# A change to a kernel

A Trainium2 kernel in Tile. Each change is traced through the code before it is run; then its result is given, and at the end why.

## The inputs

From the reference program:

~~~python
D_MODEL = 1024
BATCH = 1
SEQ = 1024
DEPTH = 1
HEAD_DIM = 64
ATTN_HEADS_PER_GROUP = 8
DILATED_GROUPS = ((128, 1), (512, 4), (2048, 16))
N_GROUPS = 3
ATTN_WIDTH = ATTN_HEADS_PER_GROUP * HEAD_DIM
N_ATTN_HEADS = N_GROUPS * ATTN_HEADS_PER_GROUP
QBLOCK = 128
N_BUCKETS = 32
MAX_DISTANCE = 2048
RWKV_HEADS = 8
RWKV_HEAD_SIZE = 64
RWKV_WIDTH = RWKV_HEADS * RWKV_HEAD_SIZE
DECAY_LORA = 64
AAA_LORA = 64
GN_EPS = 64e-5
RMS_EPS = 1e-6
QKV_COLS = 3 * N_GROUPS * ATTN_WIDTH
OFF_ATTN_GATE = QKV_COLS
OFF_RWKV = OFF_ATTN_GATE + ATTN_WIDTH
RWKV_SHIFT_COLS = 3 * RWKV_WIDTH + DECAY_LORA + AAA_LORA
OFF_RWKV_GATE = OFF_RWKV + RWKV_SHIFT_COLS
OFF_MERGE = OFF_RWKV_GATE + RWKV_WIDTH
IN_COLS = OFF_MERGE + 2 * D_MODEL
DEPTH_2 = 2
N_A_LAYERS = DEPTH_2 // 2
N_B_LAYERS = DEPTH_2 - N_A_LAYERS
CHUNK = 128
A_WIDTH = 2 * D_MODEL
A_GROUPS = 8
A_GROUP_CH = A_WIDTH // A_GROUPS
N_Q_HEADS = D_MODEL // HEAD_DIM
N_KV_HEADS = 4
Q_PER_KV = N_Q_HEADS // N_KV_HEADS
def setup_inputs(seed=0):
    out = dict(first_inputs(seed))
    for name, value in second_inputs(seed + 1).items():
        if name != "x":
            out[name + "_2"] = value
    return out
def setup_inputs(seed=0):
    import zlib
    import numpy as np
    out = dict(_drawn_inputs(seed))
    spreads = {}
    factors = {'rwkv_ln_b': 5.25, 'a_ln_g_2': 2.926, 'a_ln_b_2': 6.997}
    for name, (base, spread) in spreads.items():
        noise = np.random.default_rng([zlib.crc32(name.encode()), seed]).standard_normal(out[name].shape)
        drawn = base * np.exp(spread * noise) if base else spread * noise
        out[name] = __import__('jax').numpy.asarray(drawn.astype(out[name].dtype))
    for name, factor in factors.items():
        out[name] = (out[name] * factor).astype(out[name].dtype)
    return out
~~~

## The kernel

This version passes the check below. Parts that the changes do not touch are left out, as marked.

~~~python
import math
from contextlib import ExitStack
import numpy as np
import concourse.bass as bass
import concourse.tile as tile
from concourse import mybir
F32 = mybir.dt.float32
F32R = mybir.dt.float32r
I32 = mybir.dt.int32
AF = mybir.ActivationFunctionType
ALU = mybir.AluOpType
AX = mybir.AxisListType
PSUM = bass.MemoryType.PSUM
DRAM = bass.MemoryType.DRAM
T = 1024
D = 1024
NEG = -1.0e30
DECAY = 0.5 * math.exp(-0.5)
DILATIONS = (1, 4, 16)
STEPS = 128
NG_LATE = 5
C_ID, C_TRI, C_MASK, C_ONES, C_I2, C_HS, C_CAU, C_IB = 0, 128, 256, 384, 512, 576, 640, 768
C_END = 1024
def t5_bucket(dist):
    d = np.maximum(np.asarray(dist), 0)
    ratio = np.log(np.maximum(d, 1).astype(np.float32) / 16) / np.float32(math.log(2048 / 16))
    large = 16 + (ratio * 16).astype(np.int32)
    large = np.minimum(large, 31)
    return np.where(d < 16, d, large).astype(np.int32)
# ... lines 30 to 62 left out
    def __init__(self, wait=2):
        self.gens = []
        self.wait = wait
        self.left = 0
    def add(self, g):
        self.gens.append(g)
    def tick(self):
        if self.left > 0:
            self.left -= 1
            return
        w = self.step()
        self.left = (w or self.wait) - 1
    def step(self):
        while self.gens:
            try:
                return next(self.gens[0]) or self.wait
            except StopIteration:
                self.gens.pop(0)
        return 0
class Bag:
    def __init__(self):
        self.gens = []
    def add(self, g):
        self.gens.append([0, g])
    def tick(self):
        for e in list(self.gens):
            if e[0] > 0:
                e[0] -= 1
            else:
                self.advance(e)
    def advance(self, e):
        try:
            e[0] = (next(e[1]) or 2) - 1
        except StopIteration:
            self.gens.remove(e)
    def step(self):
        if self.gens:
            self.advance(self.gens[0])
        return 0
class Core:
    def __init__(self, tc, I, out):
        self.tc, self.nc, self.I, self.out = tc, tc.nc, I, out
        self.lanes = []
        self.jit = None
        self.ticks = 0
        self.late = []
        self.mms = 0
    def s2(self, name, dtype=F32, parts=128):
        t = self.S2.tile([parts, 512], dtype, tag="s2", name=name)
        return t
    def s4(self, name, dtype=F32, parts=128):
        t = self.S4.tile([parts, 1024], dtype, tag="s4", name=name)
        return t
    def bank(self, name="pb"):
        t = self.pb.tile([128, 512], F32, tag="b", name=name)
        return t
    def store(self, dst, src, n=4):
        self.late.append([n, dst, src])
    def flush(self):
        for _, dst, src in self.late:
            self.nc.sync.dma_start(dst, src)
        self.late = []
    def tick(self):
        self.ticks += 1
        for e in self.late:
            e[0] -= 1
        while self.late and self.late[0][0] <= 0:
            _, dst, src = self.late.pop(0)
            self.nc.sync.dma_start(dst, src)
        self.w_step()
        for ln in list(self.lanes):
            ln.tick()
        if self.jit is not None:
            self.jit()
    def drain(self, *lanes):
        while any(ln.gens for ln in lanes):
            for ln in lanes:
                ln.step()
    NRAW = 2
    def w_setup(self, pieces):
        self.pieces = pieces
        self.wr, self.wh = {}, {}
        self.w_dma, self.w_split, self.w_half = 0, 0, 0
        self.w_live = {}
        self.w_cap = {"f": 2, "t": 4, "k": 3, "k4": 4}
    def w_load(self):
        i = self.w_dma
        ap, kind, gain = self.pieces[i]
        t = self.s4("wraw")
        a, b = ap.shape[1], ap.shape[2]
        self.nc.sync.dma_start(t.rearrange("p (a b) -> p a b", a=a), ap)
        self.wr[i] = (t, a, b)
        self.w_dma += 1
# ... lines 156 to 159 left out
        _, kind, gain = self.pieces[i]
# ... lines 161 to 167 left out
        his, los, _, _ = self.wh[i]
# ... lines 169 to 178 left out
    def w_can_load(self):
        return self.w_dma < len(self.pieces) and self.w_dma - self.NRAW < self.w_split
    def w_can_split(self):
        if self.w_split >= self.w_dma:
            return False
        kind = self.pieces[self.w_split][1]
        return self.w_half > 0 or self.w_live.get(kind, 0) < self.w_cap[kind]
    def w_step(self):
        while self.w_can_load():
            self.w_load()
        if self.w_can_split():
            self.w_split_half()
    def w_get(self, i):
        while self.w_split <= i:
            while self.w_can_load():
                self.w_load()
            assert self.w_can_split(), (i, self.w_split, self.w_live)
            self.w_split_half()
        his, los, a, b = self.wh[i]
        m = a // 2
        def at(k):
            s = slice((k % m) * b, (k % m) * b + b)
            return his[k // m][:, s], los[k // m][:, s]
        return at
    def w_free(self, i):
        del self.wh[i]
        self.w_live[self.pieces[i][1]] -= 1
    def mm(self, ps, KT, op, after=None):
        nc = self.nc
        n, last = 0, 3 * KT - 1
        for k in range(KT):
            lh, ll, rh, rl = op(k)
            for a, b in ((lh, rh), (lh, rl), (ll, rh)):
                nc.tensor.matmul(ps, lhsT=a, rhs=b, start=(n == 0), stop=(n == last))
                n += 1
                if n % 4 == 0 and n <= last:
                    self.tick()
            if after is not None:
                after(k)
    def group(self, i, act, KT, half, evac, off=0):
        w = self.w_get(i)
        ps = self.pd.tile([128, 512], F32, tag="pd", name="pd")
        def op(k):
            wh, wl = w(k)
            ah, al = act(k, half)
            return wh[:, off:off + 128], wl[:, off:off + 128], ah, al
        self.mm(ps, KT, op)
        evac(ps, half)
        self.tick()
    def group_t(self, i0, act, KT, tt, evac, after=None, free=False):
        ps = self.pd.tile([128, 512], F32, tag="pd", name="pd")
        def op(k):
            wh, wl = self.w_get(i0 + k // 2)(k % 2)
            ah, al = act(k, tt)
            return ah, al, wh, wl
        def aft(k):
            if free and k % 2:
                self.w_free(i0 + k // 2)
            if after is not None:
                after(k)
# ... lines 239 to 241 left out
    def rsqrt(self, pool, x, out=None, n=3):
        nc = self.nc
        shp = list(x.shape)
        y = pool.tile(shp, F32, tag="nt_0", name="nt_0")
        nc.vector.tensor_scalar(out=y.bitcast(I32), in0=x.bitcast(I32), scalar1=-0.5, scalar2=1597463007.0,
                                op0=ALU.mult, op1=ALU.add)
        for i in range(n):
            a = pool.tile(shp, F32, tag="nt_a", name="nt_a")
            nc.vector.tensor_tensor(out=a, in0=y, in1=y, op=ALU.mult)
            b = pool.tile(shp, F32, tag="nt_b", name="nt_b")
            nc.vector.scalar_tensor_tensor(out=b, in0=a, scalar=-0.5, in1=x, op0=ALU.mult, op1=ALU.mult)
            y2 = out if out is not None and i == n - 1 else pool.tile(shp, F32, tag="nt_y", name="nt_y")
# ... lines 254 to 256 left out
    def rms(self, ss, out=None):
        ms = self.sm.tile(list(ss.shape), F32, tag="ms", name="ms")
        self.nc.vector.tensor_scalar(out=ms, in0=ss, scalar1=1.0 / D, scalar2=1e-6, op0=ALU.mult, op1=ALU.add)
        return self.rsqrt(self.sm, ms, out)
    def a8(self, name, dtype=F32R):
        t = self.A.tile([128, 4, 512], dtype, tag="a8", name=name)
        return t
    @staticmethod
    def act_views(hi, lo):
        def f(k, half):
            return hi[half, k // 4][:, k % 4, :], lo[half, k // 4][:, k % 4, :]
        def t(k, tt):
            s = slice((tt % 4) * 128, (tt % 4) * 128 + 128)
            return hi[tt // 4, k // 4][:, k % 4, s], lo[tt // 4, k // 4][:, k % 4, s]
        return f, t
# ... lines 272 to 286 left out
class Rwkv(Core):
    S4_LIM = 13
    def load_params(self):
        nc, I = self.nc, self.I
        def col(name, n):
            t = self.const.tile([128, n], F32, name="p_" + name)
            src = I[name]
            if name == "rwkv_r_k":
                src = src.rearrange("o h d -> o (h d)")
            nc.sync.dma_start(t, src.rearrange("o (c p) -> p (o c)", p=128))
            return t
        def fix(name, src, a, b):
            t = self.const.tile([128, src.shape[1]], F32, name=name)
            nc.gpsimd.tensor_scalar(out=t, in0=src, scalar1=a, scalar2=b, op0=ALU.mult, op1=ALU.add)
            return t
# ... lines 302 to 312 left out
    def rw_setup(self):
        nc, I = self.nc, self.I
# ... lines 315 to 321 left out
        for i in range(2):
# ... lines 323 to 325 left out
            ks = self.const.tile([128, 4, 2, 2], F32, name=f"KS{i}")
# ... lines 327 to 332 left out
        self.OR = self.dram.tile([4, 128, T], F32, name="OR")
# ... lines 334 to 338 left out
    def rw_lanes(self):
        return [self.lane_b, self.lane_i, self.lane_f]
    def rw_pump(self, cond):
        while not cond():
            for ln in self.rw_lanes():
                ln.step()
    def rw_add(self, p):
        self.lane_f.add(self.rw_front(p, 0))
        self.lane_f.add(self.rw_front(p, 1))
    def f4(self, name):
        while self.n4 + self.inv_need >= self.S4_LIM:
            yield 1
        self.n4 += 1
        t = self.s4(name)
        return t
    def shift_evac(self, dst, mcol, after=None):
        nc = self.nc
        carry = self.sm.tile([128, 1], F32, tag="carry", name="carry")
        def evac(ps, half):
            s = slice(512 * half, 512 * half + 512)
            m, om = self.mix[:, mcol:mcol + 1], self.omix[:, mcol:mcol + 1]
            A = self.s2("shA")
# ... lines 361 to 373 left out
    def rw_front(self, p, hf):
# ... lines 375 to 380 left out
        GAM, KS, TT = self.GAM, self.KS[par], self.TT[par]
        K = self.K
# ... lines 383 to 408 left out
        AR = ARt.rearrange("p (c a e t) -> p c a e t", a=2, e=2, t=64)
        BKt = yield from self.f4("BK")
        BK = BKt.rearrange("p (c x) -> p c x", x=256)
# ... lines 412 to 421 left out
        gC = self.sm.tile([128, 8], F32, tag="gC", name="gC", bufs=4)
# ... lines 423 to 441 left out
        for e in range(2):
            o = 0 if e else 64
            km = self.sm.tile([128, 4, 2], F32, tag="km", name="km")
            nc.vector.tensor_scalar(out=km[o:o + 64], in0=n2[o:o + 64, :, e, :], scalar1=1e-24, scalar2=None, op0=ALU.max)
            kr = self.sm.tile([128, 4, 2], F32, tag="kr", name="kr")
# ... lines 447 to 456 left out
        UV = UVt.rearrange("p (c e h d) -> p c e h d", c=4, e=2, h=2)
# ... lines 458 to 471 left out
        BS = BSt.rearrange("p (c e h d) -> p c e h d", c=4, e=2, h=2)
# ... lines 473 to 484 left out
        GA_ = GAt.rearrange("p (e c h t) -> p e c h t", e=2, c=4, h=2)
        GR_ = GRt.rearrange("p (e c h t) -> p e c h t", e=2, c=4, h=2)
# ... lines 487 to 524 left out
    def rw_inv(self, p, hf, d):
        nc = self.nc
        TT = self.TT[hf]
        GA_ = d["GA"]
        Gt = self.s2("Gd")
        Gd = Gt[:, 0:256].rearrange("p (n t) -> p n t", t=32)
        TN = Gt[:, 256:512].rearrange("p (n t) -> p n t", t=32)
# ... lines 532 to 540 left out
        X = Xt[:, 0:256].rearrange("p (a b) -> p a b", b=32)
# ... lines 542 to 544 left out
        U = Ut.rearrange("p (a b) -> p a b", b=32)
# ... lines 546 to 566 left out
    def rw_back(self, p, hf, d):
# ... lines 568 to 570 left out
        K = self.K
# ... lines 572 to 575 left out
        ps = pp()
# ... lines 577 to 584 left out
        Z = Zt[:, 0:256].rearrange("p (c h t) -> p c h t", c=4, h=2)
# ... lines 586 to 588 left out
        ps = pp()
# ... lines 590 to 619 left out
        NT = NTt.rearrange("p (c e t) -> p e c t", e=2, t=64)
# ... lines 621 to 640 left out
        S = self.S
        ps = pp()
        pS = ps.rearrange("p (c t) -> p c t", t=64)
        for c in range(8):
# ... lines 645 to 652 left out
            for h in range(2):
                hs = slice(64 * h, 64 * h + 64)
                nc.tensor.matmul(pS[hs, c, :], lhsT=BS[:, c // 2, c % 2, h, :], rhs=UV[:, c // 2, c % 2, h, :],
                                 start=True, stop=False)
            for h in range(2):
                hs = slice(64 * h, 64 * h + 64)
                nc.tensor.matmul(pS[hs, c, :], lhsT=NT[hs, c % 2, c // 2, :], rhs=S[hs, c, :], start=False, stop=True)
            nc.vector.tensor_scalar(out=nxt, in0=pS[:, c, :], scalar1=gC[:, c:c + 1], scalar2=None, op0=ALU.mult)
            yield 1
        yt = self.s2("yd")
        yd = yt.rearrange("p (c h d) -> p c h d", c=4, h=2)
        mu = self.sm.tile([128, 2, 4], F32, tag="gmu", name="gmu")
        for h in range(2):
            ps = pp()
            pY = ps[:, 0:256].rearrange("p (c d) -> p c d", d=64)
            hs = slice(64 * h, 64 * h + 64)
            for c in range(4):
                for e in range(2):
                    nc.tensor.matmul(pY[64 * e:64 * e + 64, c, :], lhsT=Rv[:, c, e, h, :], rhs=UV[:, c, e, h, :],
                                     start=True, stop=False)
                for e in range(2):
                    nc.tensor.matmul(pY[64 * e:64 * e + 64, c, :], lhsT=Rp[hs, e, c, :], rhs=S[hs, 2 * c + e, :],
                                     start=False, stop=True)
            sm = self.sm.tile([128, 4], F32, tag="gsum", name="gsum")
            nc.vector.tensor_reduce(out=sm, in_=pY, axis=AX.X, op=ALU.add)
# ... lines 678 to 685 left out
        vs = self.sm.tile([128, 4, 2], F32, tag="gvs", name="gvs")
        nc.vector.tensor_reduce(out=vs, in_=ysq, axis=AX.X, op=ALU.add)
        var = self.sm.tile([128, 4, 2], F32, tag="gvar", name="gvar")
# ... lines 689 to 692 left out
        ps = pp()
# ... lines 694 to 696 left out
        nc.scalar.activation(out=o1, in_=ps, func=AF.Identity, scale=self.ln_w[:, p:p + 1], bias=self.ln_b[:, p:p + 1])
        nc.gpsimd.tensor_tensor(out=o1, in0=o1, in1=bv, op=ALU.add)
        self.store(self.OR[p][:, 512 * hf:512 * hf + 512], o1, 6)
        yield
class Attn(Rwkv):
    def att_setup(self):
        self.pipe, self.to_norm, self.depth, self.pace = [], [], 1, (4, 4)
        self.att_O = {}
        self.SD = self.dram.tile([4, 3, 2, 2, T], F32, name="SD")
        self.WD = self.dram.tile([4, 3, 2, T], F32, name="WD")
        self.OA = self.dram.tile([4, 128, T], F32, name="OA")
        self.lane_a, self.lane_m = Lane(2), Lane(4)
    def att_bias(self):
        nc, I = self.nc, self.I
        hot = self.s4("hot")
        nc.sync.dma_start(hot[0:33, 0:768], I["const_hot"].rearrange("b g e -> b (g e)"))
        F = self.s4("Fb")
        tab = self.s2("tab")
        nc.gpsimd.memset(tab[32:33, 0:24], NEG)
        nc.sync.dma_start(tab[0:32, 0:24], I["rel_bias"])
        yield 6
        FD = self.FD = self.dram.tile([3, 8, 64, 256], F32, name="FD")
        for g in range(3):
            ps = self.bank()
            nc.tensor.matmul(ps[0:8, 0:256], lhsT=tab[0:33, 8 * g:8 * g + 8], rhs=hot[0:33, 256 * g:256 * g + 256],
                             start=True, stop=True)
            nc.vector.tensor_copy(out=F[0:8, 256 * g:256 * g + 256], in_=ps[0:8, 0:256])
            yield 1
# ... lines 725 to 727 left out
    def att_bias_load(self):
        nc, FD = self.nc, self.FD
        base = FD[0, 0, 0:1, :]
        self.BT = []
        for g in range(3):
            t = self.s4("BT")
            b = t[:, 0:768].rearrange("p (n k) -> p n k", n=4)
            for h in range(2):
                src = bass.AP(tensor=base.tensor, offset=base.offset + 16384 * (8 * g + h) + 63,
                              ap=[[255, 64], [32768, 4], [1, 192]])
                nc.sync.dma_start(b[64 * h:64 * h + 64], src)
            self.BT.append(b)
    @staticmethod
    def perm(t, dil):
        return t.rearrange("p (r l) -> p l r", r=dil)
    def att_evac(self, dst, dil, scale):
        nc = self.nc
        def evac(ps, half):
            n = 512 // dil
            if dil == 1:
                o, i = dst[:, 512 * half:512 * half + 512], ps
            else:
                o = self.perm(dst, dil)[:, n * half:n * half + n, :]
                i = ps.rearrange("p (l r) -> p l r", r=dil)
            if half == 0 or scale is not None:
                nc.scalar.activation(out=o, in_=i, func=AF.Copy, scale=1.0 if scale is None else scale)
            else:
                nc.vector.tensor_copy(out=o, in_=i)
        return evac
    def att_v(self, u):
        nc = self.nc
        Vt = self.s4("V")
        V = Vt.rearrange("p (i c) -> p i c", i=8)
        u["V"] = [(V, 0), (V, 64)]
        for q in range(2):
            ps = self.bank()
            for j in range(4):
                i = 4 * q + j
# ... lines 766 to 769 left out
            else:
                nc.scalar.copy(out=V[:, 4 * q:4 * q + 4, :], in_=pv)
            yield
    def att_Q(self, u, b):
        nc = self.nc
        q, k, L = u["q"], u["k"], u["L"]
        ps = self.bank()
        nks, cols = [], []
        for s in range(2):
            sb = 2 * b + s
            nk = 64 * (min((64 * sb % L) // 64, 2) + 1)
            end = 192 * (s + 1) if L > 64 or s == 0 else 256
            nks.append(nk)
            cols.append(slice(end - nk, end))
            for h in range(2):
                hs = slice(64 * h, 64 * h + 64)
                nc.tensor.matmul(ps[hs, cols[s]], lhsT=q[hs, 64 * sb:64 * sb + 64],
                                 rhs=k[hs, 64 * sb + 64 - nk:64 * sb + 64], start=True, stop=True)
        return dict(u=u, b=b, ps=ps, nk=nks, cols=cols)
    def att_S(self, it):
        nc = self.nc
        u, b, ps, nks, cols = it["u"], it["b"], it.pop("ps"), it["nk"], it["cols"]
        BT, ST = u["bias"], u["ST"]
        sb = slice(2 * b, 2 * b + 2)
        Sx = self.s2("Sx")
        Pt = it["P"] = self.s2("P")
        for s in range(2):
            nc.vector.tensor_tensor_reduce(out=Sx[:, cols[s]], in0=ps[:, cols[s]], in1=BT[:, 192 - nks[s]:192], scale=-1.0,
                                           scalar=3.0e38, op0=ALU.add, op1=ALU.min, accum_out=ST[:, 0, 2 * b + s:2 * b + s + 1])
        if "nsink" in u:
            nc.vector.tensor_scalar(out=ST[:, 0, sb], in0=ST[:, 0, sb], scalar1=u["nsink"], scalar2=None, op0=ALU.min)
        for s in range(2):
            nc.scalar.activation(out=Pt[:, cols[s]], in_=Sx[:, cols[s]], func=AF.Exp, scale=-1.0,
                                 bias=ST[:, 0, 2 * b + s:2 * b + s + 1], accum_out=ST[:, 1, 2 * b + s:2 * b + s + 1])
        self.att_norm()
        if "nsink" in u:
            es = self.sm.tile([128, 2], F32, tag="es", name="es", bufs=3)
            nc.scalar.activation(out=es, in_=ST[:, 0, sb], func=AF.Exp, bias=u["sink"])
            it["es"] = es
            self.to_norm.append(it)
    def att_norm(self):
        nc = self.nc
        while self.to_norm:
            it = self.to_norm.pop()
            es, b = it["es"], it["b"]
            nc.vector.tensor_tensor(out=es, in0=es, in1=it["u"]["ST"][:, 1, 2 * b:2 * b + 2], op=ALU.add)
            rd = self.sm.tile([128, 2], F32, tag="rd", name="rd", bufs=3)
            nc.vector.reciprocal(out=rd, in_=es)
            for s, c in enumerate(it["cols"]):
                nc.vector.tensor_scalar(out=it["P"][:, c], in0=it["P"][:, c], scalar1=rd[:, s:s + 1], scalar2=None, op0=ALU.mult)
    def att_B(self, it):
        nc = self.nc
        Pt, nk = it["P"], it["nk"]
        ps = self.bank()
        PT = self.s2("PT")
        it["PT"] = PT
        tr = lambda x, m=128: nc.tensor.transpose(ps[0:m, 128 * x:128 * x + 128], Pt[:, 128 * x:128 * x + m], self.ident)
        if nk == [64, 128]:
            tr(1, 64)
            tr(2)
            nc.scalar.copy(out=PT[0:64, 128:256], in_=ps[0:64, 128:256])
            nc.scalar.copy(out=PT[:, 256:384], in_=ps[:, 256:384])
        elif nk == [64, 64]:
            tr(1)
            nc.vector.tensor_copy(out=PT[:, 128:256], in_=ps[:, 128:256])
        else:
            tr(0)
            tr(1)
            tr(2)
            nc.scalar.copy(out=PT[:, 0:384], in_=ps[:, 0:384])
    def att_C(self, it):
        nc = self.nc
        u, b, PT, nk = it["u"], it["b"], it["PT"], it["nk"]
        if b == 0:
            u["O"] = [self.bank("psO"), self.bank("psO")]
        lo, hi, full = slice(0, 64), slice(64, 128), slice(0, 128)
        if nk == [64, 64]:
            plan = [[(1, lo, b)], [(1, hi, b)]]
        else:
            plan = [[(1, lo, b)], [(2, full, b)]]
            if nk[0] == 192:
                plan = [[(0, full, b - 1), (1, lo, b)], [(2, full, b), (1, hi, b - 1)]]
        for s in range(2):
            n = len(plan[s])
            for i, (blk, rows, vt) in enumerate(plan[s]):
                for h in range(2):
                    V, c = u["V"][h]
                    nc.tensor.matmul(u["O"][s][64 * h:64 * h + 64, 64 * b:64 * b + 64], lhsT=V[rows, vt, c:c + 64],
                                     rhs=PT[rows, 128 * blk + 64 * h:128 * blk + 64 * h + 64], start=(i == 0), stop=(i == n - 1))
        if b == 7:
            Og = self.s4("Og")
            Ov = Og.rearrange("p (b s q) -> p s b q", b=8, s=2)
            for s in range(2):
                src = u["O"][s].rearrange("p (b q) -> p b q", q=64)
                if s:
                    nc.vector.tensor_copy(out=Ov[:, s], in_=src)
                else:
                    nc.scalar.copy(out=Ov[:, s], in_=src)
            u["end"](u, Og)
    def att_end1(self, u, Og):
        nc = self.nc
        p, g = u["p"], u["g"]
        self.att_O.setdefault(p, {})[g] = Og
        ps = self.bank()
        nc.tensor.transpose(ps[0:32, 0:128], u["STt"], self.ident)
        stt = self.s2("stt")
        nc.vector.tensor_copy(out=stt[0:32, 0:128], in_=ps[0:32, 0:128])
        for ms in range(2):
            self.store(self.SD[p, g, ms].rearrange("h (s q) -> s h q", q=64),
                       stt[16 * ms:16 * ms + 16, 0:128].rearrange("s (h q) -> s h q", h=2), 3)
        if g == 2:
            self.lane_m.add(self.att_merge(p))
    def att_begin(self):
        while self.lane_i.gens or self.lane_b.gens:
            yield 1
        self.att_bias_load()
        yield 6
    def att_unit(self, u):
        if "bias" not in u:
            u["bias"] = self.BT[u["g"]][:, u["p"], :]
        t = self.sm.tile([128, 32], F32, tag="ST", name="ST", bufs=3)
        u["STt"] = t
        u["ST"] = t.rearrange("p (m s) -> p m s", m=2)
        for b in range(8):
            if len(self.pipe) > self.depth:
                self.att_C(self.pipe.pop(0))
            it = self.att_Q(u, b)
            if len(self.pipe) >= self.depth:
                self.att_B(self.pipe[-self.depth])
            self.att_S(it)
            self.pipe.append(it)
            yield self.pace[b % 2]
    def att_flush(self):
        self.att_norm()
        while self.pipe:
            if "PT" in self.pipe[0]:
                self.att_C(self.pipe.pop(0))
            rest = [it for it in self.pipe if "PT" not in it]
            if rest:
                self.att_B(rest[0])
            yield self.pace[0]
    def att_merge(self, p):
# ... lines 912 to 917 left out
        SD = self.SD[p]
# ... lines 919 to 927 left out
        for g in (1, 2):
            dil = DILATIONS[g]
            nc.gpsimd.tensor_copy(out=nat[:, :, g, :].rearrange("p m (l r) -> p m l r", r=dil),
                                  in_=raw[:, :, g, :].rearrange("p m (r l) -> p m l r", r=dil))
        nc.gpsimd.tensor_copy(out=nat[:, :, 0, :], in_=raw[:, :, 0, :])
        yield 4
        wt, wst = self.s2("mw"), self.s2("mws")
# ... lines 935 to 951 left out
        O = self.att_O.pop(p)
        for g in range(3):
# ... lines 954 to 958 left out
            if g == 0:
                nc.gpsimd.tensor_tensor(out=O[0], in0=O[0], in1=Wb, op=ALU.mult)
            else:
                wv = Wb.rearrange("p (l r) -> p l r", r=dil)
                nc.gpsimd.tensor_tensor(out=wv, in0=self.perm(O[g], dil), in1=wv, op=ALU.mult)
                nc.gpsimd.tensor_tensor(out=O[0], in0=O[0], in1=Wb, op=ALU.add)
            yield 3
        if p < 3:
# ... lines 967 to 972 left out
class Kernel(Attn):
    def setup(self, es):
        tc, nc, I = self.tc, self.nc, self.I
        P = lambda n, b, **k: es.enter_context(tc.tile_pool(name=n, bufs=b, **k))
# ... lines 977 to 985 left out
        self.K = self.const.tile([128, C_END], F32, name="K")
        self.ident = self.K[:, C_ID:C_ID + 128]
        dt = lambda name, shape: self.dram.tile(shape, F32, name=name)
        self.SZR, self.SZA = dt("SZR", [4, 128, T]), dt("SZA", [4, 128, T])
        self.GT = dt("GT", [16, 128, T])
        by_half = lambda name, n: [dt(f"{name}{h}", [n, 128, 512]) for h in range(2)]
        self.Y = by_half("Y", 16)
        self.X1, self.X2 = dt("X1", [T, D]), dt("X2", [T, D])
        self.lane_n = Bag()
        self.att_done = set()
    def plan(self):
        I = self.I
        km = lambda ap: ap.rearrange("(k p) f -> p k f", p=128)
        w_in = km(I["w_in"][0])
        pc = []
        self.first = {}
        def fm(name, view, cols, gain=None):
            self.first[name] = len(pc)
            for c in cols:
                pc.append((view[:, :, c:c + 128], "f", gain))
        def tm(name, view, KT, kind):
            self.first[name] = len(pc)
            n = view.shape[2]
            for c in range(0, n, 512):
                for k in range(0, KT, 2):
                    pc.append((view[:, k:k + 2, c:c + 512], kind, None))
        self.order_g = list(range(57, 57 + NG_LATE))
        zg = list(range(53, 57)) + list(range(36, 40)) + list(range(57 + NG_LATE, 73))
        order = [52]
        n = len(zg)
        for p in range(4):
            order += [40 + p, 44 + p, 48 + p] + zg[n * p // 4:n * (p + 1) // 4]
# ... lines 1018 to 1021 left out
        def up(name, key):
            self.first[key] = len(pc)
            v = km(I[name][0])
            for c in range(0, 1024, 256):
                pc.append((v[:, :, c:c + 256], "k", None))
        def proj(name, KT, half, key, last="k"):
            self.first[key, half] = len(pc)
            v = km(I[name][0])
            for c in (0, 512):
                for k in range(0, KT, 2):
                    pc.append((v[:, k:k + 2, c:c + 512], last if half and c else "k", None))
# ... lines 1033 to 1040 left out
        for half in range(2):
            proj("a_w_out_2", 16, half, "a_out")
        self.first["bkv"] = len(pc)
        for name in ("w_v_2", "w_k_2") * 2:
            for c in (0, 128):
# ... lines 1046 to 1051 left out
    def bc_row(self, name):
        t = self.s4("row")
        self.nc.sync.dma_start(t, self.I[name].to_broadcast([128, 1024]))
        return t
    def phase0(self):
        nc, I = self.nc, self.I
        xt = {}
        def load(tt):
            t = self.s4("xt")
            nc.sync.dma_start(t, I["x"][0, 128 * tt:128 * tt + 128, :])
            xt[tt] = t
# ... lines 1063 to 1072 left out
        def steps(t0):
            xh = []
            ss = self.sm.tile([128, 2], F32, tag="ss", name="ss")
# ... lines 1076 to 1098 left out
    def ev_g(self, dst):
        nc = self.nc
        def evac(ps, half):
            t = self.s2("gt")
            nc.scalar.activation(out=t, in_=ps, func=AF.Tanh, scale=0.5)
            self.store(dst[:, 512 * half:512 * half + 512], t)
        return evac
# ... lines 1106 to 1111 left out
        def ev_low():
            def after(s):
                nc.scalar.activation(out=self.low[0:64, s], in_=self.low[0:64, s], func=AF.Tanh)
            return self.shift_evac(self.low, 12, after)
        def ev_z(dst):
            def evac(ps, half):
                t = self.s2("zt")
                nc.scalar.activation(out=t, in_=ps, func=AF.Tanh, scale=0.5)
                nc.vector.scalar_tensor_tensor(out=t, in0=t, scalar=1.0, in1=ps, op0=ALU.add, op1=ALU.mult)
                self.store(dst[:, 512 * half:512 * half + 512], t)
            return evac
# ... lines 1123 to 1180 left out
        self.lane_a.wait, self.pace = 1, (2, 2)
# ... lines 1182 to 1204 left out
    def gate_setup(self):
# ... lines 1206 to 1209 left out
        def start():
            for half in range(2):
                h, l = self.a8("or_hi"), self.a8("or_lo")
                self.or_h[half, 0], self.or_l[half, 0] = h, l
                for pr in range(4):
                    self.lane_g.add(self.gated(self.OR, self.SZR, half, pr, h[:, pr, :], l[:, pr, :], None, self.or_done))
                    yield 4
        self.lane_g.add(start())
    def split(self, src, hi, lo, scale=None):
        nc = self.nc
        nc.scalar.activation(out=hi, in_=src, func=AF.Copy)
        nc.vector.tensor_tensor(out=lo, in0=src, in1=hi.bitcast(F32), op=ALU.subtract)
# ... lines 1222 to 1226 left out
        both = [(f, half) for f in range(4, 8) for half in range(2)]
        seq = [("r", f, half) for f, half in lead + both] + [("a", f, half) for f, half in lead + both]
        def gate(n):
            if n < 32:
                t = self.s2("gate")
                key, f, half = seq[n]
                nc.sync.dma_start(t, self.GT[f + 8 * (key == "r")][:, 512 * half:512 * half + 512])
                gts[n] = t
        def ev_r(n):
            f = seq[n][1]
            def evac(ps, half):
                if f % 4 == 0:
                    m1[half, f // 4] = self.a8("m1", F32)
                nc.vector.scalar_tensor_tensor(out=m1[half, f // 4][:, f % 4, :], in0=gts.pop(n), scalar=1.0, in1=ps,
                                               op0=ALU.add, op1=ALU.mult)
            return evac
# ... lines 1243 to 1266 left out
        def mg_split():
            g, (h, l) = late.pop(0)
            nc.scalar.activation(out=h, in_=g, func=AF.Copy, scale=0.5)
            nc.vector.scalar_tensor_tensor(out=l, in0=g, scalar=0.5, in1=h.bitcast(F32), op0=ALU.mult, op1=ALU.subtract)
        hi, lo = {}, {}
# ... lines 1272 to 1290 left out
        act, _ = self.act_views(self.or_h, self.or_l)
# ... lines 1292 to 1310 left out
    def out_proj(self, name, KT, post, xsrc, xdst, nxt, act):
# ... lines 1312 to 1316 left out
        KP = KT // 2
        def run(half, lanes):
            self.lanes = lanes
            og, x = {}, {}
            ss = self.sm.tile([128, 2, 4], F32, tag="oss", name="oss")
            for c in range(2):
                i0 = self.first[name, half] + c * KP
                ps = [self.pd.tile([128, 512], F32, tag="pd", name="pd") for _ in range(2)] + [self.bank() for _ in range(2)]
# ... lines 1325 to 1339 left out
                def load_x(j):
                    if nxt is not None:
                        x[j] = self.s4("xr")
                    elif j % 2 == 0:
                        xp = self.a8("xr", F32).rearrange("p k t -> p (k t)")
                        x[j], x[j + 1] = xp[:, 0:1024], xp[:, 1024:2048]
                    tt = 4 * half + j
                    nc.sync.dma_start(x[j], xsrc[128 * tt:128 * tt + 128, :])
# ... lines 1348 to 1367 left out
        def last(tt, og, x, ss):
            st = self.sm.tile([128, 1], F32, tag="lst", name="lst")
            nc.vector.tensor_tensor(out=st, in0=ss[:, 0], in1=ss[:, 1], op=ALU.add)
            r = self.rms(st)
            for h in range(2):
                s = slice(512 * h, 512 * h + 512)
                nc.vector.scalar_tensor_tensor(out=x[:, s], in0=og[h], scalar=r, in1=x[:, s], op0=ALU.mult, op1=ALU.add)
                nc.sync.dma_start(xdst[128 * tt:128 * tt + 128, s], x[:, s])
        def norm(half, og, x, ss):
            yield 2
            r = self.sm.tile([128, 4], F32, tag="or", name="or")
            st = self.sm.tile([128, 4], F32, tag="ost", name="ost")
            nc.vector.tensor_tensor(out=st, in0=ss[:, 0], in1=ss[:, 1], op=ALU.add)
            self.rms(st, r)
            sv = self.sm.tile([128, 2, 4], F32, tag="osv", name="osv")
# ... lines 1383 to 1396 left out
            r2 = self.sm.tile([128, 4], F32, tag="or2", name="or2")
            nc.vector.tensor_tensor(out=st, in0=sv[:, 0], in1=sv[:, 1], op=ALU.add)
            self.rms(st, r2)
            def scaled(j):
                for h in range(2):
                    xs = x[j][:, 512 * h:512 * h + 512]
                    if gnext is None:
                        nc.vector.tensor_scalar(out=og[h, j], in0=xs, scalar1=r2[:, j:j + 1], scalar2=None, op0=ALU.mult)
                    else:
                        nc.vector.scalar_tensor_tensor(out=og[h, j], in0=xs, scalar=r2[:, j:j + 1],
                                                       in1=gnext[:, 512 * h:512 * h + 512], op0=ALU.mult, op1=ALU.mult)
# ... lines 1408 to 1415 left out
    def stream(self, src, KT, in_a):
        nc = self.nc
        KP = KT // 2
# ... lines 1419 to 1421 left out
        def load():
            half, q = divmod(st["load"], KP)
            t = self.s4("yraw")
            nc.sync.dma_start(t.rearrange("p (k t) -> p k t", k=2), src[half][2 * q:2 * q + 2].rearrange("k p t -> p k t"))
            raw[st["load"]] = t
            st["load"] += 1
# ... lines 1428 to 1445 left out
        def jit():
            st["wait"] -= 1
            if st["wait"] <= 0 and st["split"] < min(self.jit_limit, 2 * KP):
                split()
                st["wait"] = 3
        def act(k, half):
            while (half, k) not in hl:
                split()
            return hl[half, k]
        self.jit = jit
        return act
    def gmlp_prep(self):
        nc, I = self.nc, self.I
        self.WC = self.s4("WC")
        WC = self.WC.rearrange("p (g t) -> p g t", g=8)
        for q in range(2):
# ... lines 1462 to 1464 left out
            yield 6
            ps = self.bank()
            for g in range(4):
                nc.tensor.transpose(ps[:, 128 * g:128 * g + 128], ws[:, g, :], self.ident)
# ... lines 1469 to 1473 left out
        for q in range(2):
            nc.sync.dma_start(self.RQ[q][1:2, :], I["a_b_s_2"][:, 4 * q:4 * q + 4].rearrange("o g t -> o (g t)"))
            ps = self.bank()
            nc.tensor.matmul(ps[0:1, :], lhsT=self.K[:, C_CAU + 127:C_CAU + 128], rhs=self.WC[:, 512 * q:512 * q + 512],
                             start=True, stop=True)
            nc.vector.tensor_copy(out=self.RQ[q][0:1, :], in_=ps[0:1, :])
            yield
        for q in range(4):
            nc.gpsimd.memset(self.LQ[q][0:2, :], 1.0)
            nc.sync.dma_start(self.LQ[q][0:1, :], I["a_ln_b_2"][:, 512 * q:512 * q + 512])
        self.hg = self.const.tile([128, 16], F32, name="hg")
        nc.sync.dma_start(self.hg, I["a_ln_g_2"].rearrange("o (c p) -> p (o c)", p=128))
        nc.gpsimd.tensor_scalar(out=self.hg, in0=self.hg, scalar1=0.5, scalar2=None, op0=ALU.mult)
        yield
    def phase3(self):
# ... lines 1489 to 1493 left out
        V = {}
        bst = self.const.tile([128, 8, 4, 6], F32, name="bst")
        def vt(tt, q):
            if (tt, q // 2) not in V:
                V[tt, q // 2] = self.s4("V")
            return V[tt, q // 2][:, 512 * (q % 2):512 * (q % 2) + 512]
        def ln(tt):
            mv = self.sm.tile([128, 2], F32, tag="mv", name="mv")
            nc.vector.bn_aggr(out=mv, in_=bst[:, tt].rearrange("p a b -> p (a b)"))
            var = self.sm.tile([128, 1], F32, tag="lv", name="lv")
            nc.vector.tensor_scalar(out=var, in0=mv[:, 1:2], scalar1=1e-6, scalar2=None, op0=ALU.add)
            r = self.rsqrt(self.sm, var)
            yield 1
            for q in range(4):
                v = vt(tt, q)
                nc.vector.tensor_scalar(out=v, in0=v, scalar1=mv[:, 0:1], scalar2=r, op0=ALU.subtract, op1=ALU.mult)
                if q % 2:
                    yield 1
# ... lines 1512 to 1514 left out
        for q in range(4):
            def ev(ps, tt, q=q):
                v = vt(tt, q)
                nc.scalar.activation(out=v, in_=ps, func=AF.Gelu_apprx_tanh)
                nc.vector.bn_stats(out=bst[:, tt, q, :], in_=v)
                if q == 3:
                    lane_l.add(ln(tt))
            for tt in range(8):
                while tt not in done:
                    self.lane_n.step()
                self.group_t(i0 + 4 * q, self.act_t, 8, tt, ev, free=(tt == 7))
# ... lines 1526 to 1529 left out
        WC = self.WC.rearrange("p (g t) -> p g t", g=8)
        i0 = self.first["a_zu"]
        def spatial(ct, out):
            g = ct // 2
            psq = self.bank()
            nc.tensor.matmul(psq[:, 0:128], lhsT=self.LQ[ct // 4][0:2, 128 * (ct % 4):128 * (ct % 4) + 128],
                             rhs=self.RQ[g // 4][0:2, 128 * (g % 4):128 * (g % 4) + 128], start=True, stop=True)
            Q = self.s2("Q")
            nc.scalar.activation(out=Q[:, 0:128], in_=psq[:, 0:128], func=AF.Copy, scale=0.5)
            out["Q"] = Q
            yield 1
            for half in range(2):
                ps = self.bank()
                for j in range(4):
                    tt = 4 * half + j
                    v = V[tt, ct // 8]
                    nc.tensor.matmul(ps[:, 128 * j:128 * j + 128], lhsT=v[:, 128 * (ct % 8):128 * (ct % 8) + 128],
                                     rhs=WC[:, g, :], start=True, stop=True)
                    if j % 2:
                        yield 1
                out[half] = ps
        for ct in range(16):
# ... lines 1552 to 1554 left out
            def ev_z(ps, half):
                t = self.s2("tz")
                nc.scalar.activation(out=t, in_=ps, func=AF.Tanh, scale=0.5)
                nc.vector.scalar_tensor_tensor(out=t, in0=t, scalar=1.0, in1=ps, op0=ALU.add, op1=ALU.mult)
                tz[half] = t
            def ev_u(ps, half):
                t = self.s2("u")
                nc.scalar.activation(out=t, in_=ps, func=AF.Gelu_apprx_tanh)
                nc.gpsimd.tensor_tensor(out=t, in0=t, in1=tz[half], op=ALU.mult)
                y = self.s2("y")
                nc.vector.scalar_tensor_tensor(out=y.rearrange("p (n t) -> p n t", n=4),
                                               in0=sp[half].rearrange("p (n t) -> p n t", n=4), scalar=self.hg[:, ct:ct + 1],
                                               in1=sp["Q"][:, 0:128].unsqueeze(1).to_broadcast([128, 4, 128]),
                                               op0=ALU.mult, op1=ALU.add)
                nc.vector.tensor_tensor(out=y, in0=y, in1=t, op=ALU.mult)
                self.store(self.Y[half][ct], y)
            order = [(0, 0), (0, 1), (1, 0), (1, 1)]
            if ct == 15:
# ... lines 1573 to 1576 left out
                self.jit_limit = 2
            for n, (j, half) in enumerate(order):
                if n == 1 and ct == 15 or n == 2 and ct < 15:
                    if ct == 0:
# ... lines 1581 to 1595 left out
    def _late(self, lane, ev, sp):
        def f(ps, half):
            while half not in sp:
                lane.step()
            ev(ps, half)
        return f
    def swa_prep(self):
        nc, I = self.nc, self.I
        t = self.s2("swa")
        nc.sync.dma_start(t[:, 0:384], I["const_swa"].rearrange("p a k -> p (a k)"))
        sl = self.const.tile([128, 8], F32, name="slope")
        nc.sync.dma_start(sl, I["const_slope"])
        self.sink = self.const.tile([128, 8], F32, name="sink")
        self.nsink = self.const.tile([128, 8], F32, name="nsink")
        for h in range(2):
            nc.sync.dma_start(self.sink[64 * h:64 * h + 64, :],
                              I["b_sinks_2"].rearrange("o (p h) -> h o p", h=2)[h].to_broadcast([64, 8]))
        yield 6
        nc.gpsimd.tensor_scalar(out=self.nsink, in0=self.sink, scalar1=-1.0, scalar2=None, op0=ALU.mult)
        self.B2 = []
        for q in range(2):
            b = self.s4("B2")
            for j in range(4):
                p = 4 * q + j
                nc.vector.scalar_tensor_tensor(out=b[:, 192 * j:192 * j + 192], in0=t[:, 0:192], scalar=sl[:, p:p + 1],
                                               in1=t[:, 192:384], op0=ALU.mult, op1=ALU.add)
                self.B2.append(b[:, 192 * j:192 * j + 192])
            yield 1
    def phase4(self):
        nc = self.nc
        lane_w = Lane(2)
        self.lane_a = Lane(1)
        self.pipe, self.depth, self.pace = [], 3, (2, 3)
        self.lanes = [self.lane_n, lane_w, self.lane_a]
        lane_w.add(self.swa_prep())
        act, done = self.act_f, self.act_done
        i0 = self.first["bkv"]
        us = [dict(vT=self.s4("vT")) for _ in range(2)]
        K2 = [self.s4("K2") for _ in range(4)]
        def ev_k(j):
            def evac(ps, half):
                s = slice(512 * half, 512 * half + 512)
                for a in range(2):
                    src = ps[64 * a:64 * a + 64, :]
                    for b in range(2):
                        if b:
                            nc.vector.tensor_copy(out=K2[2 * j + a][64 * b:64 * b + 64, s], in_=src)
                        else:
                            nc.scalar.copy(out=K2[2 * j + a][64 * b:64 * b + 64, s], in_=src)
            return evac
        for half in range(2):
            if half:
                self.drain(self.lane_n)
            for n in range(4):
                j = n % 2
                ev = ev_k(j) if n > 1 else self.att_evac(us[j]["vT"], 1, None)
                i = i0 + 4 * half + n
                self.group(i, act, 8, half, ev)
# ... lines 1654 to 1658 left out
        yb = {}
        def end(u, Og):
            self.Oh[u["p"]] = Og
        def make_z(p):
            def ev_z(ps, half):
                while p not in self.Oh:
                    self.lane_a.step()
                s = slice(512 * half, 512 * half + 512)
                t = self.s2("tz")
                nc.scalar.activation(out=t, in_=ps, func=AF.Tanh, scale=0.5)
# ... lines 1669 to 1677 left out
        for n, c in enumerate(self.order_b):
# ... lines 1679 to 1683 left out
            if c < 8:
# ... lines 1685 to 1687 left out
                V = us[kv // 2]["V"][0][0]
# ... lines 1689 to 1693 left out
        self.flush()
        self.out3 = self.out_proj("b_out", 8, "b_post_g_2", self.X2, self.out, None, lambda k, half: yb[k, half])
        for half in range(2):
            self.out3(half, [self.lane_n])
        self.drain(self.lane_n)
        self.flush()
    def run(self):
        with self.tc.manual_schedule(), ExitStack() as es:
            self.setup(es)
            nc, I = self.nc, self.I
            self.kvg = self.const.tile([128, 8], F32, name="kvg")
            self.bpg = self.const.tile([128, 8], F32, name="bpg")
            self.plan()
            self.phase0()
            nc.sync.dma_start(self.kvg, I["kv_norm_g_2"].rearrange("(k p) -> p k", p=128))
# ... lines 1709 to 1714 left out
INS = ["x", "pre_norm_gain", "w_in", "rel_bias", "rwkv_shift_mix", "rwkv_w0", "rwkv_w_up", "rwkv_a0", "rwkv_a_up",
# ... lines 1716 to 1718 left out
def kernel_body(tc, I, out):
    Kernel(tc, I, out).run()
def kernel(**inputs):
# ... lines 1722 to 1724 left out
    arrays, I = {}, {}
    values = {name: np.ascontiguousarray(inputs[name]) for name in INS}
    values.update(shape_constants())
    for name, a in values.items():
        arrays[f"in_{name}_dram"] = a
        I[name] = nc.dram_tensor(f"in_{name}_dram", a.shape, mybir.dt.from_np(a.dtype), kind="ExternalInput").ap()
    out = nc.dram_tensor("out_0_dram", (1, T, D), F32, kind="ExternalOutput").ap()
# ... lines 1732 to 1736 left out
~~~

## The check

Each version is built for the chip and then run in the instruction-level simulator with its race detector on. The run must end, and the outputs must be finite and agree with the reference within bounds. A version can fail by a data race, a semaphore race, a deadlock, NaN or inf, wrong values, a read of memory that it has not written, or a refusal by the build. The simulator fills memory that was never written with NaN and refuses most reads of bytes that still belong to an earlier tile. Tile gives a tile its slot at its first write; tiles of one tag take their slots in the order in which the code first writes them, while other ready work may be reordered; a deadlock over slots is found when the kernel is built.

## Change 1, to the kernel above

~~~diff
--- before.py
+++ after.py
@@ -821,50 +821,56 @@
         nc = self.nc
         Pt, nk = it["P"], it["nk"]
         ps = self.bank()
-        PT = self.s2("PT")
-        it["PT"] = PT
+        PT = it["PT"] = self.PTs[self.pt_n % len(self.PTs)]
+        self.pt_n += 1
+        lo, hi = slice(0, 64), slice(64, 128)
         tr = lambda x, m=128: nc.tensor.transpose(ps[0:m, 128 * x:128 * x + 128], Pt[:, 128 * x:128 * x + m], self.ident)
-        if nk == [64, 128]:
+        one = nk == [64, 128]
+        if nk == [64, 64]:
+            tr(1)
+        elif one:
             tr(1, 64)
             tr(2)
-            nc.scalar.copy(out=PT[0:64, 128:256], in_=ps[0:64, 128:256])
-            nc.scalar.copy(out=PT[:, 256:384], in_=ps[:, 256:384])
-        elif nk == [64, 64]:
-            tr(1)
-            nc.vector.tensor_copy(out=PT[:, 128:256], in_=ps[:, 128:256])
+            nc.scalar.copy(out=PT[:, 384:512], in_=ps[:, 256:384])
         else:
             tr(0)
             tr(1)
             tr(2)
-            nc.scalar.copy(out=PT[:, 0:384], in_=ps[:, 0:384])
+            b2 = lambda t, n: t[:, 0:128 * n].rearrange("p (a x) -> p a x", x=128)[:, 0:n:n - 1, :]
+            nc.scalar.copy(out=b2(PT, 4), in_=b2(ps, 3))
+        if not one:
+            nc.scalar.copy(out=PT[hi, 128:256], in_=ps[hi, 128:256])
+        nc.scalar.copy(out=PT[lo, 256:384], in_=ps[lo, 128:256])
     def att_C(self, it):
         nc = self.nc
         u, b, PT, nk = it["u"], it["b"], it["PT"], it["nk"]
+        if b % 4 == 0:
+            u["O"] = self.bank("psO")
         if b == 0:
-            u["O"] = [self.bank("psO"), self.bank("psO")]
-        lo, hi, full = slice(0, 64), slice(64, 128), slice(0, 128)
+            u["Og"] = self.s4("Og")
+        O = lambda h: u["O"][64 * h:64 * h + 64, 128 * (b % 4):128 * (b % 4) + 128]
         if nk == [64, 64]:
-            plan = [[(1, lo, b)], [(1, hi, b)]]
-        else:
-            plan = [[(1, lo, b)], [(2, full, b)]]
-            if nk[0] == 192:
-                plan = [[(0, full, b - 1), (1, lo, b)], [(2, full, b), (1, hi, b - 1)]]
-        for s in range(2):
-            n = len(plan[s])
-            for i, (blk, rows, vt) in enumerate(plan[s]):
+            for s, rows in enumerate((slice(0, 64), slice(64, 128))):
                 for h in range(2):
                     V, c = u["V"][h]
-                    nc.tensor.matmul(u["O"][s][64 * h:64 * h + 64, 64 * b:64 * b + 64], lhsT=V[rows, vt, c:c + 64],
-                                     rhs=PT[rows, 128 * blk + 64 * h:128 * blk + 64 * h + 64], start=(i == 0), stop=(i == n - 1))
+                    x = 256 - 128 * s + 64 * h
+                    nc.tensor.matmul(O(h)[:, 64 * s:64 * s + 64], lhsT=V[rows, b, c:c + 64], rhs=PT[rows, x:x + 64],
+                                     start=True, stop=True)
+        else:
+            tiles = (1,) if nk[0] == 64 else (0, 1)
+            for t in tiles:
+                for h in range(2):
+                    V, c = u["V"][h]
+                    rhs = PT[:, 256 * t:256 * t + 256].rearrange("p (s x) -> p s x", s=2)[:, :, 64 * h:64 * h + 64]
+                    nc.tensor.matmul(O(h).rearrange("p (s x) -> p s x", s=2), lhsT=V[:, b - 1 + t, c:c + 64], rhs=rhs,
+                                     start=t == tiles[0], stop=t == 1)
+        if b % 4 == 3:
+            Og = u["Og"]
+            if b == 7:
+                nc.vector.tensor_copy(out=Og[:, 512:1024], in_=u["O"])
+            else:
+                nc.scalar.copy(out=Og[:, 0:512], in_=u["O"])
         if b == 7:
-            Og = self.s4("Og")
-            Ov = Og.rearrange("p (b s q) -> p s b q", b=8, s=2)
-            for s in range(2):
-                src = u["O"][s].rearrange("p (b q) -> p b q", q=64)
-                if s:
-                    nc.vector.tensor_copy(out=Ov[:, s], in_=src)
-                else:
-                    nc.scalar.copy(out=Ov[:, s], in_=src)
             u["end"](u, Og)
     def att_end1(self, u, Og):
         nc = self.nc
@@ -879,10 +885,16 @@
                        stt[16 * ms:16 * ms + 16, 0:128].rearrange("s (h q) -> s h q", h=2), 3)
         if g == 2:
             self.lane_m.add(self.att_merge(p))
+    def att_zero(self, n):
+        self.PTs, self.pt_n = [self.s2("PT") for _ in range(n)], 0
+        for t in self.PTs:
+            self.nc.gpsimd.memset(t[0:64, 128:256], 0.0)
+            self.nc.gpsimd.memset(t[64:128, 256:384], 0.0)
     def att_begin(self):
         while self.lane_i.gens or self.lane_b.gens:
             yield 1
         self.att_bias_load()
+        self.att_zero(3)
         yield 6
     def att_unit(self, u):
         if "bias" not in u:
@@ -1626,6 +1638,7 @@
         lane_w = Lane(2)
         self.lane_a = Lane(1)
         self.pipe, self.depth, self.pace = [], 3, (2, 3)
+        self.att_zero(3)
         self.lanes = [self.lane_n, lane_w, self.lane_a]
         lane_w.add(self.swa_prep())
         act, done = self.act_f, self.act_done
~~~

### Trace

1. Hunks in order.
- `att_B`: `PT` comes from a fixed ring `self.PTs[self.pt_n % 3]` instead of a fresh `s2` tile. New layout: ps block 0 to PT[:, 0:128], ps block 2 to PT[:, 384:512], ps[hi, 128:256] to PT[hi, 128:256], ps[lo, 128:256] to PT[lo, 256:384].
- `att_C`: one `psO` bank (tag "b") per four b; `Og` (s4) named at b == 0; new matmul plans; evacuation at b == 3 and b == 7.
- `att_zero(n)`: n s2 tiles, memsets of [0:64, 128:256] and [64:128, 256:384].
- `att_begin` and `phase4` each call `att_zero(3)`.

2. Are the values right for nk == [192, 192]? Query sub-blocks are 2b and 2b+1. P columns 0:192 hold keys of sub-blocks 2b-2, 2b-1, 2b for s=0. Columns 192:384 hold keys 2b-1, 2b, 2b+1 for s=1. So ps block 0 is s0 against V tile b-1, and block 2 is s1 against V tile b. Block 1 has lo rows s0/key 2b and hi rows s1/key 2b-1. Matmul t=0 reads PT[:, 0:256] with V tile b-1: s=0 gets block 0, s=1 gets zero lo rows plus hi rows for key 2b-1. Matmul t=1 reads PT[:, 256:512] with V tile b: s=0 gets lo rows for key 2b plus zero hi rows, s=1 gets block 2. This matches the old plan. `b2(PT, 4)` with step 3 picks blocks 0 and 3; `b2(ps, 3)` with step 2 picks 0 and 2.

3. nk == [64, 128]: cols are 128:192 and 256:384. `tr(1, 64)` writes ps[0:64, 128:256]; `if not one` skips the unwritten hi rows. `tiles = (1,)` reads PT[:, 256:512]: lo rows copied, hi rows zero, block 3 copied. All bytes read have a writer. A mixed nk such as [128, 192] cannot arise, since 128b mod L gives s=0 either 64 or 192 keys.

4. Does the ring overwrite a PT before its reader? In `phase4` depth is 3. Trip b=3: pipe length 3, no C, B(0) takes slot 0. Trip b=4: C(0), then B(1) into slot 1. Trip b=5: C(1), B(2) into slot 2; then C(2), B(3) into slot 0. Only one PT is outstanding. In `att_flush` the pipe holds 4 items with only the first transposed: C, then B of the next, repeated. Depth 1 behaves the same way. Tile orders write after read on the same tile, so the ring is safe. The zeroed regions receive no copy in any branch.

5. Accumulation bits in `psO`. h=0 writes partitions 0:64, h=1 writes 64:128, so different quadrants. For each h the order is start (t=0) then accumulate (t=1), with only the other h between. The Trainium skill, PSUM — Partial Sum Buffer, states that a start clears bits, not data, over the bank and the quadrants written. The start of b+1 therefore leaves b's finished columns intact. The output view (s x) is contiguous over 128 columns, 128*(b%4) at most 384:512, in bounds.

6. `Og` layout: old "p (b s q)" is column 128b+64s+q. New: bank column 128(b%4)+64s+q, copied to 0:512 at b=3 and 512:1024 at b=7. Same. `Og` is bound at b == 7 because 7 % 4 == 3. C items run in pipe order, so `u["O"]` is the right bank.

7. nk == [64, 64], which needs L = 64. With dilation 16 and T = 1024 the group g=2 has 64 positions per residue, and `att_Q` has the branch `L > 64 or s == 0 else 256` for it, so this case runs. The lines that set `u["L"]` are left out. Values: s=0 reads x = 256+64h, rows lo; s=1 reads x = 128+64h, rows hi. Both are the copied regions, so operands are right.

8. Where do those four matmuls write? For b=0:
- s=0, h=0: lhsT V[0:64], out O[0:64, 0:64].
- s=0, h=1: lhsT V[0:64], out O[64:128, 0:64].
- s=1, h=0: lhsT V[64:128], out O[0:64, 64:128].
- s=1, h=1: lhsT V[64:128], out O[64:128, 64:128].
The s=0 pair uses array rows 0:64, the s=1 pair rows 64:128. The first and third write the same bank and the same quadrants 0 and 1 from different row tiles of one 64x64 tiling mode. The Trainium skill, PSUM — Partial Sum Buffer, says different row tiles may not access one bank at the same time, software must synchronise them, and such writes to one bank and quadrant raise a collision. The Trainium skill, TensorE: Matmul & The Clock Gate, says matmuls in distinct row groups run concurrently, so issue order does not separate them.

9. Does any line order them? They write disjoint columns of one tile and share no written operand. Tile gives two TensorE instructions queue order only, which does not cover row tiles. No wait or other-engine instruction stands between them. The old code kept `u["O"][s]` in two banks, and for [64, 64] rows lo went to bank 0 and rows hi to bank 1; that separation is what the change removes. In the old [192, 192] plan each bank also held one half-row tile only: lo in bank 0, hi in bank 1. Elsewhere the kernel pairs row tiles with different output quadrants, as in `att_Q` with `ps[hs, ...]` and `q[hs, ...]`. This is an unordered bank conflict on every b of every g=2 unit.

10. Slots of tag "s2": three PT tiles are now held from the memset to their last read, where the old code held one at a time. The pool size in `setup` is left out, so a slot deadlock cannot be summed. The first ring's last reads precede `phase4`, so the two rings do not overlap. `Og` is first written at b=3 rather than b=7, a small longer hold of one s4 slot. Bank pressure falls from two `psO` banks to about one.

11. Operand legality: GpSimd memsets touch SBUF only, starting at partitions 0 and 64. ScalarE copies read PSUM with matching partitions. All copies from one transposed bank now sit on ScalarE, so no two engines read it together. The b=3 ScalarE copy and the b=7 VectorE copy read different banks. If `phase4` reached `att_zero` late it would matter, but it is called before any unit is added.

12. Weighing. Values, ring reuse and initialisation close. The row-tile conflict of steps 8 and 9 is structural and recurs in every L = 64 unit, so it ranks first; the race detector is expected to report it as a PSUM bank conflict. A build refusal of the same pattern, or a slot deadlock on "s2", is possible but rests on unseen lines. The forecast is a data race.

Verdict before the run: it fails with a data race (chance of passing: 22 in 100).

### Result

The version failed with a data race.

~~~text
PsumBankConflict: PSUM bank conflict (core 0): PE WRITE(psO_7383) and the earlier PE WRITE(psO_7383) both use PSUM bank 3, partitions 0-31, and nothing orders them: the earlier instruction is PE instruction #4056 and engine PE is only synchronized with PE instructions through #4039. PSUM collision: two Tensor Engine matmuls from different row tiles (stationary operands at SBUF partitions 0 and 64, tiling mode 64x64) write the same PSUM bank quadrant (partitions 0-63 and 0-63) without ordering. The PE array runs different row tiles of one tiling mode concurrently; on trn2 this is NRT error 1004 (PSUM_COLLISION) at 4 or more fp32 columns per matmul and silently wrong sums at 1-2 columns.
Prior Instruction I-7385 :  PE Matmult wait:S[Activation_49]>=446 out=[dt.float32@psO_7383_set:[[512, 64], [1, 64]]] in=[dt.float32@PT_6483_set+256:[[512, 64], [1, 64]], dt.float32@V_7260_set:[[1024, 64], [1, 64]]] start_tensor_calc=True stop_tensor_calc=True tile_size=(64, 64) tile_position=(0, 0) 
Current Instruction I-7387 :  PE Matmult out=[dt.float32@psO_7383_set+64:[[512, 64], [1, 64]]] in=[dt.float32@PT_6483_set+32896:[[512, 64], [1, 64]], dt.float32@V_7260_set+65536:[[1024, 64], [1, 64]]] start_tensor_calc=True stop_tensor_calc=True tile_size=(64, 64) tile_position=(64, 0) 
~~~

## Trying a fix

Steps 8 and 9: I-7385 (`s=0`, `h=0`) and I-7387 (`s=1`, `h=0`) write `psO_7383` in bank 3 from tile positions (0, 0) and (64, 0). One row tile per bank is needed; the zeroed halves of `PT` permit full-row operands and one bank.

~~~diff
--- before.py
+++ after.py
@@ -851,9 +851,9 @@
         O = lambda h: u["O"][64 * h:64 * h + 64, 128 * (b % 4):128 * (b % 4) + 128]
         if nk == [64, 64]:
-            for s, rows in enumerate((slice(0, 64), slice(64, 128))):
+            for s in range(2):
                 for h in range(2):
                     V, c = u["V"][h]
                     x = 256 - 128 * s + 64 * h
-                    nc.tensor.matmul(O(h)[:, 64 * s:64 * s + 64], lhsT=V[rows, b, c:c + 64], rhs=PT[rows, x:x + 64],
+                    nc.tensor.matmul(O(h)[:, 64 * s:64 * s + 64], lhsT=V[:, b, c:c + 64], rhs=PT[:, x:x + 64],
                                      start=True, stop=True)
         else:
~~~

All four matmuls now contract 128 rows, so no two differ in row tile. For `s=0`, `PT[:, 256:384]` has the copied low rows and zero high rows; for `s=1`, `PT[:, 128:256]` has zero low rows and the copied high rows. The added products are zero, and both memsets cover every extra byte read. No slot or bank is added, and the build already passed. The remaining risk is a fault in `phase4` or another later part that the first one hid. Chance of passing: 90 in 100.

The patched version passed the check.

The run confirms that full-row operands cure the conflict in the simulator; the patched version was not run on a chip. The single `psO` bank stays; the overlap of two half-row tiles is given up. "One row tile per bank is needed" is too strong: `att_Q` uses two in one bank, in different quadrants. "both memsets cover every extra byte read" holds for `PT` alone: the extra `V` rows are data, and must be finite for the added products to be zero. Some of the lines of `att_v` that fill them are left out, so here the try rests on the run.

## Why change 1 failed

The rule is the one that step 8 cites from the PSUM page: two TensorE writes from different row tiles of one tiling mode into one bank quadrant need synchronisation, and disjoint columns do not help. Before the change `[self.bank("psO"), self.bank("psO")]` protected the same row tiles, one bank per s. A chip would be harmed too (not run): the colliding matmuls write 64 columns each, and from 4 columns up both sources give error 1004.

The trace in hindsight. Steps 8 and 9 decided it, and both hold.

Step 7 rested on the left-out lines that set `u["L"]`. The message settles that the branch runs: only it gives a `psO` matmul `tile_position=(64, 0)`. Step 10 rested on the left-out pool sizes in `setup`. The failing version was built and reached the race, so the "s2" slot deadlock and the build refusal left open in step 12 did not occur. The patched version keeps both `att_zero(3)` rings, the ring reuse of step 4 and the `Og` layout of step 6, and passed with them. The zeroing that steps 2 and 3 check for the other cases is also what lets the `[64, 64]` case read all 128 rows.

To carry over. When a change merges PSUM outputs from several banks into one, list each matmul's stationary start partition, its row count and its output quadrants. Matmuls from different row tiles of one tiling mode that now share a bank quadrant can collide even on disjoint columns, unless a wait or an explicit drain orders them.
